# A change to a kernel

A Trainium2 kernel in raw Bass. Each change is traced through the code before it is run; then its result is given, and at the end why.

## The inputs

From the reference program:

~~~python
D_MODEL = 1024
BATCH = 1
SEQ = 1024
DEPTH = 1
DEC_BATCH = 8
DEC_SEQ = 8
PAST_LEN = 4096
PAGE_SIZE = 128
FOX_HEADS = 8
FOX_HEAD_DIM = 64
FOX_WIDTH = FOX_HEADS * FOX_HEAD_DIM
FOX_SCALE = FOX_HEAD_DIM ** -0.5
Q_BLOCK = 128
GLA_HEADS = 4
GLA_DK = D_MODEL // 2 // GLA_HEADS
GLA_DV = D_MODEL // GLA_HEADS
GLA_KW = GLA_HEADS * GLA_DK
GLA_VW = GLA_HEADS * GLA_DV
GLA_RANK = 16
GLA_TAU = 16.0
GLA_CHUNK = 64
EPS = 1e-6
SPLIT_SIZES = (FOX_WIDTH, FOX_WIDTH, FOX_WIDTH, FOX_HEADS, FOX_WIDTH,
               GLA_KW, GLA_KW, GLA_VW, GLA_RANK, GLA_VW,
               D_MODEL, D_MODEL)
SPLIT_POINTS = tuple(int(v) for v in np.cumsum(SPLIT_SIZES)[:-1])
D_IN = int(sum(SPLIT_SIZES))
kernel_name = "fox_gla_parallel_gated_decoder_step"
_drawn_inputs = setup_inputs
def setup_inputs(seed: int = 0) -> dict:
    key = jax.random.key(seed)
    ks = jax.random.split(key, 20)
    n_pages = PAST_LEN // PAGE_SIZE
    n_used = DEC_BATCH * n_pages
    n_phys = n_used + n_used // 4
    f32 = jnp.float32
    nrm = jax.random.normal
    x_prompt = nrm(ks[0], (BATCH, SEQ, D_MODEL), f32)
    x_sample = nrm(ks[1], (DEC_BATCH, DEC_SEQ, D_MODEL), f32)
    cache_k = nrm(ks[2], (DEPTH, n_phys, PAGE_SIZE, FOX_HEADS, FOX_HEAD_DIM), f32)
    cache_v = nrm(ks[3], (DEPTH, n_phys, PAGE_SIZE, FOX_HEADS, FOX_HEAD_DIM), f32)
    cache_logf = jax.nn.log_sigmoid(5.0 + 1.5 * nrm(ks[4], (DEPTH, n_phys, PAGE_SIZE, FOX_HEADS), f32))
    state_gla = 0.5 * nrm(ks[5], (DEPTH, DEC_BATCH, GLA_HEADS, GLA_DK, GLA_DV), f32)
    page_table = jax.random.permutation(ks[6], n_phys)[:n_used].reshape(DEC_BATCH, n_pages).astype(jnp.int32)
    ln_g = 1.0 + 0.05 * nrm(ks[7], (DEPTH, D_MODEL), f32)
    w_in = nrm(ks[8], (DEPTH, D_MODEL, D_IN), f32) * D_MODEL ** -0.5
    fox_b_f = 3.0 + 3.0 * jax.random.uniform(ks[9], (DEPTH, FOX_HEADS), f32)
    q_norm_g = 1.0 + 0.05 * nrm(ks[10], (DEPTH, FOX_HEAD_DIM), f32)
    k_norm_g = 1.0 + 0.05 * nrm(ks[11], (DEPTH, FOX_HEAD_DIM), f32)
    gla_w_a2 = nrm(ks[12], (DEPTH, GLA_RANK, GLA_KW), f32) * GLA_RANK ** -0.5
    gla_b_a = 0.1 * nrm(ks[13], (DEPTH, GLA_KW), f32)
    gla_norm_g = 1.0 + 0.05 * nrm(ks[14], (DEPTH, GLA_DV), f32)
    w_up_a = nrm(ks[15], (DEPTH, FOX_WIDTH, D_MODEL), f32) * FOX_WIDTH ** -0.5
    w_up_b = nrm(ks[16], (DEPTH, GLA_VW, D_MODEL), f32) * GLA_VW ** -0.5
    w_out = nrm(ks[17], (DEPTH, D_MODEL, D_MODEL), f32) * D_MODEL ** -0.5
    return {"x_prompt": x_prompt, "x_sample": x_sample, "cache_k": cache_k, "cache_v": cache_v,
            "cache_logf": cache_logf, "state_gla": state_gla, "page_table": page_table,
            "ln_g": ln_g, "w_in": w_in, "fox_b_f": fox_b_f, "q_norm_g": q_norm_g, "k_norm_g": k_norm_g,
            "gla_w_a2": gla_w_a2, "gla_b_a": gla_b_a, "gla_norm_g": gla_norm_g,
            "w_up_a": w_up_a, "w_up_b": w_up_b, "w_out": w_out}
def setup_inputs(seed=0):
    import zlib
    import numpy as np
    out = dict(_drawn_inputs(seed))
    spreads = {}
    factors = {'cache_logf': 6.767, 'q_norm_g': 8.0, 'gla_norm_g': 3.796}
    for name, (base, spread) in spreads.items():
        noise = np.random.default_rng([zlib.crc32(name.encode()), seed]).standard_normal(out[name].shape)
        drawn = base * np.exp(spread * noise) if base else spread * noise
        out[name] = __import__('jax').numpy.asarray(drawn.astype(out[name].dtype))
    for name, factor in factors.items():
        out[name] = (out[name] * factor).astype(out[name].dtype)
    return out
~~~

## The kernel

This version passes the check below. Parts that the changes do not touch are left out, as marked.

~~~python
from contextlib import ExitStack
import numpy as np
import concourse.bass as bass
from concourse import mybir
F32 = mybir.dt.float32
F32R = mybir.dt.float32r
I32 = mybir.dt.int32
ALU = mybir.AluOpType
ACT = mybir.ActivationFunctionType
AX_X = mybir.AxisListType.X
ds = bass.ds
P = 128
D = 1024
SEQ = 1024
NB, TS = 8, 8
# ... lines 16 to 21 left out
NHP = H // 2
GH, DK, DV = 4, 128, 256
# ... lines 24 to 33 left out
CHUNKS = [(0, 384), (384, 384), (768, 320)]
LASTP = SEQ - CHUNKS[2][0]
TT = SEQ // P
# ... lines 37 to 43 left out
VEC_W = {}
# ... lines 45 to 49 left out
def constants():
# ... lines 51 to 61 left out
    quarter, pair, step = r // 32, r % 32 // TS, r % TS
    ok = (pair < 2) & (s[:, None] // TS == 2 * quarter + pair) & (s[:, None] % TS <= step)
    put("smpmax", np.where(ok, BIG, 0))
    put("smpmin", np.where(ok, -BIG, 0))
    scan = (np.arange(CHUNKS[0][1]) % CH != 0).astype(np.float32)
# ... lines 67 to 78 left out
def sigmoid_act(act, wait, inc, z, g, split=False):
    inc(act.activation(g, z, ACT.Abs), "g_abs")
    wait("g_abs")
    inc(act.activation(g, g, ACT.Exp, scale=-1.0), "g_exp")
    wait("g_exp")
    inc(act.activation(g, g, ACT.Ln, bias=1.0), "g_ln")
    if not split:
        sigmoid_act_end(act, wait, inc, g)
def sigmoid_act_end(act, wait, inc, g):
    wait("g_y")
    inc(act.activation(g, g, ACT.Exp), "g_sig")
def sigmoid_dve(dve, wait, inc, z, g):
    wait("g_ln")
    inc(dve.scalar_tensor_tensor(out=g, in0=z, scalar=0.0, in1=g, op0=ALU.min, op1=ALU.subtract), "g_y")
def fox_gla_step(nc, ins, outs, scratch):
    top = ExitStack()
    with top:
# ... lines 96 to 99 left out
        psum = top.enter_context(nc.psum_tensor("psum", [P, 8 * 512], F32))
        bank = [psum[:, n * 512:(n + 1) * 512] for n in range(8)]
# ... lines 102 to 106 left out
        def vv(name, rows=P, col=0, n=1):
            o, _ = VEC_W[name]
# ... lines 109 to 122 left out
        gates = nc.dram_tensor("tmp_gates", (2 * KT_, P, NT), F32, kind="Internal").ap()
# ... lines 124 to 126 left out
        for kind, x in tile_order() + late:
            sources.append(ins["w_tiles"][w_of["m"] + x if kind == "m" else 4 * NHP + 6 * x + kind])
        sources += [ins["w_up_b"][j] for j in range(KT_)]
        sources += [ins["w_tiles"][4 * NHP + 6 * GH + 2 * KT_ + j] for j in range(KT_)]
        stream = WeightStream(sem, ins["w_tiles"], sources, w_raw, w_hi, w_lo, h_hi, h_lo, bank)
# ... lines 132 to 140 left out
class WeightStream:
    def __init__(self, sem, dram, sources, raw, hi, lo, h_hi, h_lo, bank):
        self.dram, self.sources, self.raw, self.hi, self.lo = dram, sources, raw, hi, lo
        self.h_hi, self.h_lo, self.bank = h_hi, h_lo, bank
# ... lines 145 to 147 left out
        self.hi_set, self.lo_set = sem("w_hi_set"), sem("w_lo_set")
        self.projected = sem("w_projected")
        self.z_read = sem("z_read")
# ... lines 151 to 171 left out
    def load(self, sp, i, n):
        if self.per == 0:
            at = self.base + n + 2
            if at < len(self.sources):
                sp.wait_ge(self.lo_set, upto(0, 0, n + 2, self.base))
                sp.dma_start(self.raw[:], self.sources[at]).then_inc(self.loaded, 16)
# ... lines 178 to 193 left out
    def bank_of(self, n, c):
        return self.bank[self.ring[(3 * n + c) % len(self.ring)]][:, 0:CHUNKS[c][1]]
    def project(self, pe, i, n, c, ks=range(KT_)):
        t0, w = CHUNKS[c]
# ... lines 198 to 201 left out
        out = self.bank_of(n, c)
        for k in ks:
            for a, (wt, h) in enumerate(((self.hi, self.h_hi), (self.hi, self.h_lo), (self.lo, self.h_hi))):
# ... lines 205 to 208 left out
def build_inputs(nc, ins, outs, scratch, sem, sb, bank, con, vec, cc, vv, epsb, gq8, h_hi, h_lo, glr, stream):
    with ExitStack() as ctx:
# ... lines 211 to 228 left out
        x_scaled, x_turned, x_gained, h_hi_set, h_lo_set = (sem(n) for n in
            ("x_scaled", "x_turned", "x_gained", "h_hi_set", "h_lo_set"))
# ... lines 231 to 237 left out
        def tile_of(i, s):
            last = isinstance(i, int) and i == TT // 2
            return i * 2 + s, i, s, NSAMP if last else P, i * (2 * P) + s * P
        def tiles(eng):
# ... lines 242 to 249 left out
        with nc.Block() as block:
            @block.sync
            def _(sp):
# ... lines 253 to 259 left out
                for t, i, s, n, t0 in tiles(sp):
# ... lines 261 to 273 left out
            def _(pool):
# ... lines 275 to 279 left out
            def _(act):
# ... lines 281 to 294 left out
                for t, i, s, n, t0 in tiles(act):
# ... lines 296 to 309 left out
            def _(dve):
# ... lines 311 to 319 left out
                for t, i, s, n, t0 in tiles(dve):
# ... lines 321 to 337 left out
                for c, (t0, n) in enumerate(CHUNKS):
# ... lines 339 to 356 left out
            def _(pe):
# ... lines 358 to 360 left out
                for t, i, s, n, t0 in tiles(pe):
# ... lines 362 to 370 left out
                for c, (t0, n) in enumerate(CHUNKS):
                    for k in range(KT_):
                        for a, (w, h) in enumerate(((w_gate_hi, h_hi), (w_gate_hi, h_lo), (w_gate_lo, h_hi))):
# ... lines 374 to 381 left out
def build_fox(nc, ins, outs, scratch, sem, sb, psum, bank, cc, vv, epsb, gq8, stream, os_fm, q_s, k_s, newb):
# ... lines 383 to 387 left out
    with ExitStack() as ctx:
# ... lines 389 to 408 left out
        names = ("v_turned v_tok_set k_turned k_tok_set squared norm_mm norm_ln norm_inv "
                 "ks_kept g_abs g_exp g_ln g_y g_sig g_used s_mm s_masked s_read exp_set p_turned0 p_turned1 pt0 pt1 pv_mm "
                 "rden_set bc_mm o_scaled o_gated lf_turned2 lf_copied").split()
        S = {n: sem(n) for n in names}
# ... lines 413 to 420 left out
        def W(eng, name, i, per, k):
            eng.wait_ge(S[name], upto(i, per, k))
        def count(m, name):
            m.then_inc(S[name], 1)
        with nc.Block() as block:
            @block.sync
            def _(sp):
# ... lines 428 to 455 left out
            def _(pool):
# ... lines 457 to 467 left out
            def _(act):
# ... lines 469 to 493 left out
                with act.Fori(0, NHP) as i:
                    for n in range(4):
# ... lines 496 to 498 left out
                        for c, (t0, w) in enumerate(CHUNKS):
                            z = stream.bank_of(n, c)
# ... lines 501 to 514 left out
                            if n == G and c == 0:
                                act.wait_ge(stream.projected, stream.chunk(i, n, c))
                                W(act, "g_used", i, 2, 0)
                                sigmoid_act(act, lambda name: W(act, name, i, 3, 1), count, z, eg[:, 0:w])
# ... lines 519 to 524 left out
                    for t in range(TT):
                        if t in (2, 4):
                            c = t // 2
                            sigmoid_act_end(act, lambda name: W(act, name, i, 3, c + 1), count, eg[:, 0:CHUNKS[c][1]])
# ... lines 529 to 535 left out
                        if t in (1, 3):
# ... lines 537 to 539 left out
                            sigmoid_act(act, lambda name: W(act, name, i, 3, c + 1), count, inv[:, c - 1, 0:CHUNKS[c][1]],
                                        eg[:, 0:CHUNKS[c][1]], split=True)
# ... lines 542 to 546 left out
            def _(dve):
# ... lines 548 to 577 left out
                with dve.Fori(0, NHP) as i:
                    for n in range(4):
                        stream.split_lo(dve, i, n)
                        for c, (t0, w) in enumerate(CHUNKS):
                            z = stream.bank_of(n, c)
# ... lines 583 to 603 left out
                            if n == G and c == 0:
                                sigmoid_dve(dve, lambda name: W(dve, name, i, 3, 1), count, z, eg[:, 0:w])
# ... lines 606 to 614 left out
                    for t in range(TT + 1):
# ... lines 616 to 625 left out
                        if t in (1, 3):
                            c = t // 2 + 1
                            w = CHUNKS[c][1]
                            sigmoid_dve(dve, lambda name: W(dve, name, i, 3, c + 1), count, inv[:, c - 1, 0:w], eg[:, 0:w])
                        if t in (2, 4):
                            c = t // 2
                            t0, w = CHUNKS[c]
# ... lines 633 to 655 left out
            def _(pe):
# ... lines 657 to 711 left out
                def norm_sum(i, e):
                    w = CHUNKS[e % 3][1]
# ... lines 714 to 756 left out
SP = HALF // 512
V0, V1, GQ, GK, G0, G1 = range(6)
STAGES = NB + 2
LEAD = 12.0
LIFTED = ("kt", "pt", "pn", "od")
def decode_steps():
    out = []
    for s in range(STAGES):
        a, b = s - 1, s - 2
        has_k, has_a, has_b = s < NB, 0 <= a < NB, 0 <= b < NB
        for m in range(NPG // 4):
            if has_k:
                out += [(("kt", s, 4 * m + j), 0.45) for j in range(4)]
            if m == 0:
                if has_b:
                    out.append((("pt", b, NPG // 4 - 1), 0.25))
                if has_a:
                    out += [(("sc", a, NPG // 4 - 1), 1.0), (("new", a), 0.2), (("soft", a), 0), (("exp", a), 0), (("vn_load", a), 0)]
# ... lines 775 to 781 left out
            if m % 2 == 0 and s:
                out.append((("prep", s * SP + m // 2), 0))
# ... lines 784 to 787 left out
            if has_b:
                out += [((name, b), cost) for at, name, cost in ((1, "out", 0), (2, "od", 0.1)) if at == m]
            if has_a:
                out += [((name, a), cost) for at, name, cost in ((3, "sum", 0), (4, "pn", 0.1), (5, "pnv", 0.2)) if at == m]
    return out
GATES_AT_END = 4
def tile_order():
    out, m = [], 2 * KT_ - GATES_AT_END
    gates = [("m", x) for x in range(m)]
    for i in range(GH):
        mine = gates[m * i // GH:m * (i + 1) // GH]
        out += [(n, i) for n in (V0, V1, GQ, GK, G0)] + mine[:1]
        out += mine[1:] + [(G1, i)] if i < GH - 1 else [(G1, i)] + mine[1:]
    return out
def gla_steps():
    tiles = tile_order()
    at = {tile: n for n, tile in enumerate(tiles)}
    def z(tile):
        return [[(("z", at[tile], c, part), 1.0) for part in range(PARTS)] for c in range(3)]
    def mix(slow, quick):
        out, n = [], len(quick)
        for k, step in enumerate(slow):
            out += [step] + quick[k * n // len(slow):(k + 1) * n // len(slow)]
        return out
    def run_of(run, before):
# ... lines 813 to 825 stand in the diff
        extra |= {(V1, 0, p + 1): [(("vturn", i, 0, p), 0.44)] for p in range(3)}
        extra |= {(GQ, 0, p + 1): [(("vturn", i, 1, p), 0.44)] for p in range(2)}
        extra |= {(G0, 0, p + 1): [(("kturn", i, p), 0.44)] for p in range(3)}
        head, after_k = run_of([(n, i) for n in (V0, V1, GQ, GK)], last)
        body, last = run_of([tile for tile in tiles[at[G0, i]:at[V0, i + 1] if i + 1 < GH else len(tiles)]], after_k)
        cut = next(k for k, (step, _) in enumerate(body) if step == ("z", at[G0, i], 1, 0))
        out.append((("start", i), 0))
        for step in head + body[:cut]:
            out.append(step)
            if step[0][0] == "z":
                n, c, part = step[0][1:]
                out += extra.get((tiles[n][0], c, part), [])
                if states and (n, c) == (at[V0, i], 0):
                    out.append(states.pop(0))
        body = body[cut:]
        cut = next(k for k, (step, _) in enumerate(body) if step[0] == "z" and step[1] == at[G0, i] + 2)
        out += mix([x for t in range(3) for x in chain[t]], body[:cut])
        body = body[cut:]
# ... lines 844 to 854 stand in the diff
    steps, done, placed = [("prep", j) for j in range(SP)] + [("qbd", 0)], LEAD, 0.0
    while placed + gla[0][1] <= done:
        placed += gla[0][1]
        steps.append(gla.pop(0)[0])
    for step, cost in decode:
        steps.append(step)
        done += cost * (work - LEAD) / total
        while gla and placed + gla[0][1] <= done + 0.3:
            placed += gla[0][1]
            steps.append(gla.pop(0)[0])
# ... lines 865 to 871 stand in the diff
    GTS = TT + 1
    NK, NV, SLOTS = 5, 4, 5
    with ExitStack() as ctx:
        wa = sb(ctx, "wa", [P, DK])
        ba = sb(ctx, "ba", [P, 1])
        t1 = sb(ctx, "t1", [P, 384])
        tm = sb(ctx, "tm", [P, 384])
        kdec = sb(ctx, "kdec", [P, NT])
        q_in = sb(ctx, "q_in", [P, NT])
        k_in = sb(ctx, "k_in", [P, NT])
        v_fm = k_in
        b_last = sb(ctx, "b_last", [P, SEQ // CH + NB])
        e_last = sb(ctx, "e_last", [P, SEQ // CH + NB])
        v_tok = sb(ctx, "gv_tok", [P, GTS, DV])
        k_tok = sb(ctx, "gk_tok", [P, GTS, DK])
        gate = sb(ctx, "gate", [P, 2, NT])
        state = sb(ctx, "state", [P, 3, DV])
        att = sb(ctx, "att", [P, P])
        o_n = sb(ctx, "o_n", [P, DV])
        ost = sb(ctx, "ost", [P, 3])
        s0 = sb(ctx, "s0", [P, NB, DV])
# ... lines 893 to 905 left out
        parts = sb(ctx, "parts", [P, SP + 1])
# ... lines 907 to 913 left out
        for names, n in (("dc_mm dc_abs dc_exp dc_ln dc_min dc_y dc_cum", 3), ("v_turned vt_set", 6), ("kd_turned kd_set", 3),
                         ("bl_set", 2), ("eb_set en_set el_set dd_set ed_set ba_set wa_set st_zero", 1), ("kin_set", 3),
                         ("g_abs g_exp g_ln g_y g_sig", 6), ("m_abs m_exp m_ln m_y m_sig", 3), ("g_mul", 6), ("att_mm att_min att_set o_mm", GTS), ("u_mm", TT),
                         ("st_set", 2 * TT), ("ss_set sl_set sr_set on_set ot_mm gated", GTS), ("qd_set", 1), ("kr_set", 1),
# ... lines 918 to 920 left out
            for n_ in names.split():
                per[n_] = n
        S = {n: sem("c_" + n) for n in per}
# ... lines 924 to 932 left out
        steps = schedule()
        tiles = tile_order()
        at = {tile: n for n, tile in enumerate(tiles)}
        m_count = {tile: k for k, tile in enumerate(tile for tile in tiles if tile[0] == "m")}
        def W(eng, name, i, k):
            eng.wait_ge(S[name], upto(i, per[name], k))
        def inc(m, name):
            m.then_inc(S[name], 1)
        def run(eng, handlers):
            for st in steps:
                if st[0] in handlers:
                    handlers[st[0]](*st[1:])
        lift_of, copies = {}, {"act": 0, "dve": 0}
        for st in steps:
# ... lines 947 to 970 left out
        def lift_k(eng, copy, sig, s, p):
            wait_lifted(eng, "kt", s, p)
            W(eng, "sc_mm", 0, s * K_SETS + p // 4 - 1)
            copy(k_t[:, p // 4 % 2, :, p % 4 * PAGE:(p % 4 + 1) * PAGE], quarters(lift_bank("kt", s, p))).then_inc(sig, 1)
        def lift_p(eng, copy, sig, s, g):
            wait_lifted(eng, "pt", s, g)
            W(eng, "pv", 0, s * V_SETS + g - 1)
            copy(p_t[:, g % 2, 0:2 * P], lift_bank("pt", s, g)[:, 0:2 * P]).then_inc(sig, 1)
        rows = [slice(0, HD), slice(HD, P)]
        with nc.Block() as block:
            @block.sync
            def _(sp):
                sp.dma_start(pages[:], ins["page_table"]).then_inc(pg_in, 16)
                sp.wait_ge(pg_in, 16)
                def load(cache, s, p, dst, sig):
                    src = sp.value_load(pages[0:1, s * NPG + p:s * NPG + p + 1], min_val=0, max_val=NPHYS - 1)
                    sp.dma_start(dst, ins[cache][ds(src, 1)].rearrange("o p c -> (o p) c")).then_inc(sig, 16)
# ... lines 988 to 1003 left out
                def z(n, c, part):
                    if c == 1 and part == 1:
# ... lines 1006 to 1010 left out
                run(sp, {"kt": kstep, "pv": vstep, "z": z})
# ... lines 1012 to 1016 left out
            def _(pool):
# ... lines 1018 to 1020 left out
                def prep(j):
# ... lines 1022 to 1024 left out
                        wait_lifted(pool, "pt", (j - SLOTS) // SP, (j - SLOTS) % SP * 2 + 1)
                    s, c = j // SP, j % SP
                    for half in range(2):
                        for h in range(H):
                            r0 = head_row(h, half)
                            src = scratch["bias"][s * H + h:s * H + h + 1, half * HALF + c * 512:half * HALF + (c + 1) * 512]
                            pool.dma_start(sc[r0:r0 + TS, j % SLOTS, :], src.to_broadcast([TS, 512])).then_inc(sc_in[j % SLOTS], 16)
                def vn_load(s):
                    W(pool, "pvn", s, 0)
                    pool.dma_start(vn_raw, outs["v_s"].rearrange("a b t h d -> (a b) t (h d)")[s]).then_inc(vn_in, 16)
                def state_in(i, r):
                    if i:
                        pool.wait_ge(s1_out[r], i * 32)
                    for j in range(2):
                        pool.dma_start(s0[:, r + NHB * j, :], ins["state"][r + NHB * j, i]).then_inc(s0_in[r], 16)
                def att_step(i, t):
                    if t >= TT - NHB:
                        state_in(i, t - (TT - NHB))
                def satt(i):
                    W(pool, "st_set", i, 2 * TT)
                    pool.dma_start(outs["gla_p"][0, 0, i], state[:, 2 * TT % 3, :]).then_inc(st_out, 16)
                def sstate(i, r):
# ... lines 1047 to 1053 stand in the diff
                        W(pool, "m_sig", m_count[tiles[n]], c + 1)
                        pool.dma_start(gates[x, :, t0:t0 + w], tm[:, 0:w]).then_inc(m_out, 16)
                def end(i):
# ... lines 1057 to 1063 stand in the diff
                for r in range(NHB):
                    pool.wait_ge(s1_out[r], GH * 32)
            @block.scalar
            def _(act):
                opened(act, lift_act, *(S[n] for n in ("dc_abs dc_exp dc_ln vt_set kd_set eb_set en_set el_set ed_set g_abs g_exp g_ln g_sig "
                                                       "m_abs m_exp m_ln m_sig ss_set sl_set sr_set qb_set exp2 u_set").split()))
                A = act.activation
                act.wait_ge(pt_zero, 1)
                def copied(out, in_):
                    return A(out, in_, ACT.Copy)
                def qbd(s):
                    W(act, "new_mm", s, 0)
                    act.wait_ge(qbd_zero, 1)
                    now = slice(s * TS, (s + 1) * TS)
                    for half in range(2):
                        inc(copied(q_bd[rows[half], :, 16 + half * TS:16 + (half + 1) * TS], q_s[rows[half], :, now]), "qb_set")
                    inc(copied(kn[:], k_s[:, :, now]), "qb_set")
                def kstep(s, p):
                    if copies_it("act", "kt", s, p):
                        lift_k(act, copied, lift_act, s, p)
                def pstep(s, g):
                    if copies_it("act", "pt", s, g):
                        lift_p(act, copied, lift_act, s, g)
                def exp(s):
                    W(act, "mx3", s, 1)
                    W(act, "dn0", s, 0)
                    for c in range(SP + 1):
                        piece = sc[:, (s * SP + c) % SLOTS, :] if c < SP else sc_new[:, s % 2, 0:TS]
                        inc(A(piece, piece, ACT.Exp, bias=smst[:, 2:3], scale=-1.0, accum_out=parts[:, c:c + 1]), "exp2")
# ... lines 1093 to 1103 left out
                def decay(i, c):
                    w = CHUNKS[c][1]
# ... lines 1106 to 1108 left out
                    W(act, "g_mul", i, 0)
                    inc(A(t1[:, 0:w], bank[2][:, 0:w], ACT.Abs, bias=ba[:]), "dc_abs")
                    W(act, "dc_abs", i, c + 1)
                    inc(A(t1[:, 0:w], t1[:, 0:w], ACT.Exp, scale=-1.0), "dc_exp")
                    W(act, "dc_exp", i, c + 1)
                    inc(A(t1[:, 0:w], t1[:, 0:w], ACT.Ln, bias=1.0), "dc_ln")
                def dec_last(i):
# ... lines 1116 to 1122 left out
                def dec_neg(i):
                    W(act, "v_turned", i, 6)
                    inc(A(k_in[:], kdec[:], ACT.Exp, scale=-1.0 / TAU), "en_set")
                def dec_end(i):
                    W(act, "dd_set", i, 1)
                    inc(A(kdec[:], kdec[:], ACT.Exp, scale=1.0 / TAU), "ed_set")
                def turned(i, dst, half, p, name, mm, k):
                    W(act, mm, i, k + 1)
                    b = bank[(2, 7, 2)[p]]
                    if p < 2:
                        inc(copied(dst[:, 4 * p:4 * p + 4, half * P:(half + 1) * P], b.rearrange("p (t c) -> p t c", t=4)), name)
                    else:
                        inc(copied(dst[0:NSAMP, TT, half * P:(half + 1) * P], b[0:NSAMP, 0:P]), name)
                def vturn(i, n, p):
                    turned(i, v_tok, n, p, "vt_set", "v_turned", 3 * n + p)
                def kturn(i, p):
                    turned(i, k_tok, 0, p, "kd_set", "kd_turned", p)
                def z(n, c, part):
                    if c == 0 and part == 1:
                        stream.split_hi(act, 0, n)
                def evac(n, c):
                    kind, i = tiles[n]
                    w = CHUNKS[c][1]
                    if kind in (G0, G1):
                        e = 3 * (kind - G0) + c
# ... lines 1148 to 1161 stand in the diff
                    inc(A(o_n[:], bank[7][:, DV:2 * DV], ACT.Square, accum_out=ost[:, 0:1]), "ss_set")
                    W(act, "ss_set", i, t + 1)
                    inc(A(ost[:, 1:2], ost[:, 0:1], ACT.Ln, bias=epsb[:], scale=1.0 / DV), "sl_set")
# ... lines 1165 to 1171 stand in the diff
                opened(dve, lift_dve, *(S[n] for n in ("dc_min dc_y dc_cum bl_set dd_set ba_set wa_set st_zero kin_set g_y m_y g_mul att_min "
                                                       "att_set st_set on_set gated qd_set kr_set s1_set s_add n_add "
                                                       "mx1 mx2 mx3 dn0 dn1 dn2 dn3").split()))
                dve.memset(q_bd[:], 0.0).then_inc(qbd_zero, 1)
                dve.memset(wa[:], 0.0).then_inc(wa_zero, 1)
                dve.wait_ge(wa_zero, 1)
                dve.wait_ge(qbd_zero, 1)
                dve.wait_ge(pt_zero, 1)
                T = dve.tensor_tensor
                def kstep(s, p):
                    if copies_it("dve", "kt", s, p):
                        lift_k(dve, dve.tensor_copy, lift_dve, s, p)
                def pstep(s, g):
                    if copies_it("dve", "pt", s, g):
                        lift_p(dve, dve.tensor_copy, lift_dve, s, g)
                def low(s, a, b):
                    return sc_new[:, s % 2, TS + a:TS + b]
                def sstep(s, n):
                    if n % 2:
                        c = n // 2
                        dst = sc[:, (s * SP + c) % SLOTS, :]
# ... lines 1193 to 1212 left out
                def total(s):
                    W(dve, "exp2", s, SP + 1)
                    inc(dve.tensor_reduce(smst[:, 4:5], parts[:], AX_X, ALU.add), "dn0")
# ... lines 1216 to 1239 left out
                def decay(i, c):
                    t0, w = CHUNKS[c]
# ... lines 1242 to 1247 left out
                    inc(T(y, y, t1[:, 0:w], ALU.subtract), "dc_y")
# ... lines 1249 to 1253 left out
                def dec_last(i):
# ... lines 1255 to 1258 left out
                def dec_diff(i):
                    W(dve, "bl_set", i, 2)
                    W(dve, "eb_set", i, 1)
                    W(dve, "en_set", i, 1)
                    T(main, b_last[:, 0:np_].unsqueeze(2).to_broadcast([P, np_, CH]), main, ALU.subtract)
                    inc(T(tail, b_last[:, np_:].unsqueeze(2).to_broadcast([P, NB, TS]), tail, ALU.subtract), "dd_set")
                def z(n, c, part):
                    if c == 0 and part == 1:
                        stream.split_lo(dve, 0, n)
                def evac(n, c):
                    kind, i = tiles[n]
                    t0, w = CHUNKS[c]
                    zb = stream.bank_of(n, c)
                    dve.wait_ge(stream.projected, stream.chunk(0, n, c))
                    if kind in (V0, V1):
                        W(dve, "v_turned", i, 3 * kind)
                        W(dve, "att_mm", i, 0)
                        dve.tensor_copy(v_fm[:, t0:t0 + w], zb).then_inc(stream.z_read, 1)
                    if kind == GQ:
                        W(dve, "eb_set", i, 1)
                        dve.scalar_tensor_tensor(out=q_in[:, t0:t0 + w], in0=zb, scalar=DK ** -0.5, in1=q_in[:, t0:t0 + w],
                                                 op0=ALU.mult, op1=ALU.mult).then_inc(stream.z_read, 1)
                    if kind == GK:
# ... lines 1282 to 1296 stand in the diff
                    if kind == G0:
                        inc(T(out, zb, sig, ALU.mult), "g_mul")
                        dve.sem_inc(stream.z_read, 1)
                    if kind == G1:
                        T(sig, zb, sig, ALU.mult).then_inc(stream.z_read, 1)
                        dve.wait_ge(stream.z_read, stream.chunk(0, n, c))
                        W(dve, "gated", i, GTS if c == 2 else 3 * c + 3)
                        inc(T(out, out, sig, ALU.mult), "g_mul")
                def att_mask(i, t, w, hi, lo):
                    W(dve, "att_mm", i, t + 1)
                    W(dve, "o_mm", i, t)
                    inc(T(att[0:w], bank[7][0:w, 0:P], cc(hi, w), ALU.min), "att_min")
                    W(dve, "att_min", i, t + 1)
                    inc(T(att[0:w], att[0:w], cc(lo, w), ALU.max), "att_set")
                def att_step(i, t):
                    att_mask(i, t, P, "glamax", "glamin")
                def u_step(i, t):
                    W(dve, "u_mm", i, t + 1)
                    if t == 0:
                        W(dve, "el_set", i, 1)
                        W(dve, "st_zero", i, 1)
                        if i:
                            dve.wait_ge(st_out, i * 16)
                    for j in range(2):
                        c = 2 * t + j
                        W(dve, "st_set", i, c)
                        inc(dve.scalar_tensor_tensor(out=state[:, (c + 1) % 3, :], in0=state[:, c % 3, :], scalar=e_last[:, c:c + 1],
                                                     in1=bank[(2, 7)[j]][:, 0:DV], op0=ALU.mult, op1=ALU.add), "st_set")
                def o_norm(i, t):
                    W(dve, "sr_set", i, t + 1)
                    W(dve, "ot_mm", i, t)
                    inc(dve.tensor_scalar(o_n[:], bank[7][:, DV:2 * DV], ost[:, 2:3], None, ALU.mult), "on_set")
                def og(i, t):
                    W(dve, "ot_mm", i, t + 1)
                    if i:
                        dve.wait_ge(og_out, i * 16)
                    W(dve, "g_mul", i, min(t // 3, 2) + 1)
                    for j in range(2):
                        turned = bank[2][:, DV + j * P:DV + (j + 1) * P]
                        dst = gate[:, j, t * P:min((t + 1) * P, NT)]
                        if t == TT:
                            dst = spread(dst)
                            turned = turned.rearrange("p (r c) -> p r c", r=NHB)[:, :, 0:2 * TS]
                        if j == 0:
                            dve.scalar_tensor_tensor(out=dst, in0=turned, scalar=vv("gla_g", P, j), in1=dst, op0=ALU.mult, op1=ALU.mult)
                        else:
                            inc(dve.tensor_scalar(dst, turned, vv("gla_g", P, j), None, ALU.mult), "gated")
                def satt(i):
                    dve.wait_ge(zero_set, 1)
                    W(dve, "o_mm", i, 0)
                    src = spread(q_in[:, SEQ:NT])
                    for n, pairs in enumerate(((0,), (1,), (0, 1))):
                        for j in pairs:
                            m = dve.tensor_copy(q_sp[:, n, :, j * TS:(j + 1) * TS], src[:, :, j * TS:(j + 1) * TS])
                    inc(m, "qd_set")
                    att_mask(i, TT, NSAMP, "smpmax", "smpmin")
                    W(dve, "su_mm", i, 0)
                    for r in range(NHB):
                        m = dve.tensor_scalar(k_row[:, r, :], k_tok[0:NSAMP, TT, :], cc("rowmask", NSAMP)[:, r:r + 1], None, ALU.mult)
                    inc(m, "kr_set")
                def sstate(i, r):
                    W(dve, "su_mm", i, r + 1)
                    for j in range(2):
                        c = SEQ // CH + r + NHB * j
# ... lines 1361 to 1369 stand in the diff
                MM = pe.matmul
                def kstep(s, p):
                    a = s * NPG + p
                    pe.wait_ge(k_in_page[a % NK], 16 * (a // NK + 1))
                    wait_bank(pe, "kt", s, p)
                    for hp in range(NHP):
                        m = pe.transpose(lift_bank("kt", s, p)[:, hp * P:(hp + 1) * P], k_page[a % NK][:, hp * P:(hp + 1) * P], cc("ident"))
                    m.then_inc(lifted, 1)
                def sstep(s, n):
                    half = n % 2
                    for p in range(4 * n, 4 * n + 4):
                        wait_copied(pe, "kt", s, p)
                    if half == 0:
                        W(pe, "s_add", s, n // 2)
                    if n == 0:
                        W(pe, "qb_set", s, 3)
                        W(pe, "n_add", s, 0)
                    stream.pass_waits(pe)
                    for hp in range(NHP):
                        m = MM(bank[5][32 * hp:32 * hp + 32, :], q_bd[:, hp, 16 * (1 - half):16 * (1 - half) + 32], k_t[:, n % 2, hp, :],
                               start=(half == 0), stop=(half == 1))
                    inc(m, "sc_mm")
# ... lines 1392 to 1438 left out
                def decay(i, c):
                    t0, w = CHUNKS[c]
# ... lines 1441 to 1443 left out
                    W(pe, "gated", i, 0)
                    stream.pass_waits(pe)
                    inc(MM(bank[2][:, 0:w], wa[:], glr[:, t0:t0 + w], start=True, stop=True), "dc_mm")
                def turn(i, src, p, name, done, k):
                    W(pe, done, i, k - 1)
                    if p == 0:
                        W(pe, "dc_min", i, 3)
                        W(pe, "gated", i, 0)
# ... lines 1452 to 1456 left out
                def vturn(i, n, p):
                    pe.wait_ge(stream.z_read, stream.chunk(0, at[(V0, V1)[n], i], 2))
                    W(pe, "vt_set", i, 3 * n + p - 1)
                    turn(i, v_fm, p, "v_turned", "vt_set", 3 * n + p)
                def kturn(i, p):
                    pe.wait_ge(stream.z_read, stream.chunk(0, at[GK, i], 2))
                    W(pe, "vt_set", i, 6)
                    turn(i, kdec, p, "kd_turned", "kd_set", p)
                def z(n, c, part):
                    stream.project(pe, 0, n, c, range(part * KT_ // PARTS, (part + 1) * KT_ // PARTS))
                def att_step(i, t):
# ... lines 1468 to 1474 left out
                def u_step(i, t):
                    W(pe, "att_min", i, t + 1)
                    W(pe, "gated", i, t)
# ... lines 1478 to 1481 left out
                def o_step(i, t):
# ... lines 1483 to 1485 left out
                    MM(o, att[:], v_tok[:, t, :], start=True, stop=False, skip_group_check=True)
# ... lines 1487 to 1491 left out
                def og(i, t):
                    W(pe, "on_set", i, t + 1)
                    stream.pass_waits(pe)
                    for j in range(2):
                        m = pe.transpose(bank[2][:, DV + j * P:DV + (j + 1) * P], o_n[:, j * P:(j + 1) * P], cc("ident"))
                    inc(m, "ot_mm")
                def satt(i):
                    W(pe, "gated", i, TT)
# ... lines 1500 to 1503 left out
                def so(i):
# ... lines 1505 to 1507 left out
                    MM(o, att[0:NSAMP], v_tok[0:NSAMP, TT, :], start=True, stop=False, skip_group_check=True)
# ... lines 1509 to 1516 left out
                def sstate(i, r):
                    W(pe, "s1_set", i, 2 * r)
                    if r == 0:
                        W(pe, "kr_set", i, 1)
                        W(pe, "gated", i, GTS)
# ... lines 1522 to 1526 left out
                run(pe, {"kt": kstep, "sc": sstep, "new": new, "pt": pstep, "pv": vstep, "pn": pn, "pnv": pnv, "od": od, "decay": decay,
                         "vturn": vturn, "kturn": kturn, "z": z, "att": att_step, "u": u_step, "o": o_step, "og": og,
                         "satt": satt, "so": so, "sstate": sstate, "sog": lambda i: og(i, TT)})
def build_merge(nc, ins, outs, scratch, gates, sem, sb, bank, con, cc, stream, os_fm):
# ... lines 1531 to 1533 left out
    with ExitStack() as ctx:
# ... lines 1535 to 1542 left out
        tm = con[:, P:P + 384]
        per = {"m_abs": 3, "m_exp": 3, "m_ln": 3, "m_y": 3, "m_sig": 3, "a_mm": 3, "a_read": 3, "m_set": 3, "m_hi": 3, "m_lo": 3,
               "y_turned": 3, "y_set": 3}
        S = {n: sem("d_" + n) for n in per}
# ... lines 1547 to 1560 left out
        def W(eng, name, i, k):
            eng.wait_ge(S[name], upto(i, per[name], k))
        def inc(m, name):
            m.then_inc(S[name], 1)
# ... lines 1565 to 1569 left out
        with nc.Block() as block:
            @block.sync
            def _(sp):
# ... lines 1573 to 1631 left out
            def _(pool):
                for n in range(NG):
                    for c, (t0, w) in enumerate(CHUNKS):
# ... lines 1635 to 1638 left out
                        pool.dma_start(gates[first + n, :, t0:t0 + w], tm[:, 0:w]).then_inc(m_out, 16)
                for j in range(KT_ - 1):
                    for c, (t0, w) in enumerate(CHUNKS):
# ... lines 1642 to 1646 left out
            def _(act):
                opened(act, *(S[n] for n in ("m_abs", "m_exp", "m_ln", "m_sig", "m_hi")))
                act.activation(fox_o[:, :, SEQ:NT], os_fm[:], ACT.Copy).then_inc(os_in, 1)
                for n in range(NG):
                    for c, (t0, w) in enumerate(CHUNKS):
# ... lines 1652 to 1658 left out
                        sigmoid_act(act, lambda name: W(act, "m" + name[1:], n, c + 1), lambda m, name: inc(m, "m" + name[1:]),
                                    stream.bank_of(n, c), tm[:, 0:w])
                        if c == 0:
                            stream.split_hi(act, 0, n)
                for j in range(KT_):
                    for c, (t0, w) in enumerate(CHUNKS):
# ... lines 1665 to 1668 left out
                for j in range(KT_):
                    s = j % 2
                    for c, (t0, w) in enumerate(CHUNKS):
# ... lines 1672 to 1674 left out
                        act.activation(y_fm[s][:, t0:t0 + w], stream.bank_of(OUT + j, c), ACT.Copy).then_inc(stream.z_read, 1)
# ... lines 1676 to 1678 left out
            def _(dve):
                opened(dve, *(S[n] for n in ("m_y", "a_read", "m_set", "y_set")))
                for n in range(NG):
                    for c, (t0, w) in enumerate(CHUNKS):
# ... lines 1683 to 1685 left out
                        sigmoid_dve(dve, lambda name: W(dve, "m" + name[1:], n, c + 1), lambda m, name: inc(m, "m" + name[1:]),
                                    stream.bank_of(n, c), tm[:, 0:w])
# ... lines 1688 to 1691 left out
                for j in range(KT_):
                    for c, (t0, w) in enumerate(CHUNKS):
# ... lines 1694 to 1725 left out
            def _(pe):
# ... lines 1727 to 1734 left out
                for j in range(KT_):
                    s = (UP + j) % 2
                    pe.wait_ge(up_in[j % 2], 16 * (j // 2 + 1))
                    for c, (t0, w) in enumerate(CHUNKS):
# ... lines 1739 to 1747 left out
                        for k in range(NBR):
                            for a, (wt, v) in enumerate(((stream.hi, o_hi), (stream.hi, o_lo), (stream.lo, o_hi))):
# ... lines 1750 to 1752 left out
                def turn_y(j, tiles):
                    for t in tiles:
# ... lines 1755 to 1781 left out
def diag(flat, step, n):
    return bass.AP(flat.tensor, flat.offset, [list(flat.ap[0]), [step, n], [1, TS]])
# ... lines 1784 to 1786 left out
def kernel(x_prompt, x_sample, cache_k, cache_v, cache_logf, state_gla, page_table, ln_g, w_in, fox_b_f,
           q_norm_g, k_norm_g, gla_w_a2, gla_b_a, gla_norm_g, w_up_a, w_up_b, w_out):
    import concourse.bacc as bacc
    from concourse.bass_utils import run_bass_kernel_spmd as run
# ... lines 1791 to 1793 left out
    at = dict(zip(("fq", "fk", "fv", "ff", "fg", "gq", "gk", "gv", "glr", "gg", "ma", "mb"),
                  np.concatenate([[0], np.cumsum((FW, FW, FW, H, FW, GH * DK, GH * DK, GH * DV, RANK, GH * DV, D))])))
    wo = np.asarray(w_out)[0].reshape(KT_, P, D).transpose(1, 0, 2)
    def tile(name, j):
        if name == "w_out":
            return wo[:, :, j * P:(j + 1) * P]
        c = at[name] + j * P
        return w[:, :, c:c + P]
    order = [(n, j) for j in range(NHP) for n in ("fv", "fk", "fq", "fg")]
    order += [t for g in range(GH) for t in (("gv", 2 * g), ("gv", 2 * g + 1), ("gq", g), ("gk", g),
                                             ("gg", 2 * g), ("gg", 2 * g + 1))]
    order += [(n, j) for j in range(KT_) for n in ("ma", "mb")]
    order += [("w_out", j) for j in (*range(KT_), 0, 1)]
# ... lines 1807 to 1816 left out
    arrays = {
        "x_prompt": x_prompt, "x_sample": x_sample, "const": constants(), "vecs": vecs,
        "w_ff": w[:, :, at["ff"]:at["ff"] + H], "w_lr": w[:, :, at["glr"]:at["glr"] + RANK],
        "w_tiles": np.stack([tile(n, j) for n, j in order]),
# ... lines 1821 to 1829 left out
    for name, a in arrays.items():
        a = f(a)
        feeds[f"in_{name}"] = a
        ins[name] = nc.dram_tensor(f"in_{name}", a.shape, mybir.dt.from_np(a.dtype), kind="ExternalInput").ap()
    for name, shape in _OUTS.items():
        outs[name] = nc.dram_tensor(f"out_{name}", shape, F32, kind="ExternalOutput").ap()
    scratch = {name: nc.dram_tensor(f"tmp_{name}", shape, F32, kind="Internal").ap() for name, shape in
# ... lines 1837 to 1839 left out
    r = run(nc, [feeds], core_ids=[0]).results[0]
# ... lines 1841 to 1843 left out
~~~

## The check

Each version is built for the chip and then run in the instruction-level simulator with its race detector on. The run must end, and the outputs must be finite and agree with the reference within bounds. A version can fail by a data race, a semaphore race, a deadlock, NaN or inf, wrong values, a read of memory that it has not written, or a refusal by the build. The simulator fills memory that was never written with NaN and refuses most reads of bytes that still belong to an earlier tile. The race detector takes semaphore waits and drains, with what follows from them, as order. Queue order serves between TensorE's matmuls and transposes, except in the row-tile case below; on another engine it does not order a compute instruction's write after an earlier compute instruction's read, whatever the distance. It also counts as data races, when nothing orders them, two engines on one PSUM bank and 32-partition quadrant, reads included; two matmuls from different row tiles of one tiling mode into one bank and quadrant; and two Pool instructions in which different Q7 cores both read or both write the same 16 partitions, the cores being counted from each operand's start partition. A wait on an engine's compute instruction covers its earlier compute instructions. Most reads of SBUF or PSUM bytes last written under another tensor's name are refused, padding included.

## Change 1, to the kernel above

~~~diff
--- before.py
+++ after.py
@@ -813,13 +813,16 @@
         out, last = [], before
         for tile in run:
             for c, parts in enumerate(z(tile)):
-                out += parts[:1] + ([(("evac", *last), 0)] if last else []) + parts[1:]
+                out += parts[:1] + ([(("evac", *last), 0)] if last else [])
+                gated = last and tiles[last[0]][0] in (G0, G1, "m")
+                for k, part in enumerate(parts[1:]):
+                    out += [part] + ([((("ev_y", "ev_z")[k], *last), 0)] if gated and k < 2 else [])
                 last = (at[tile], c)
         return out, last
     out, states, last = [], [], None
     for i in range(GH):
-        chain = [[((name, i, t), cost) for name, cost in (("att", 0.3), ("u", 0.55), ("o", 1.0), ("og", 0.25))] for t in range(TT)]
-        sample = [(("satt", i), 0.3), (("so", i), 1.3), (("sog", i), 0.25)]
+        chain = [[((name, i, t), cost) for name, cost in (("att", 0.3), ("u", 0.55), ("o", 1.0), ("on", 0), ("og", 0.25))] for t in range(TT)]
+        sample = [(("satt", i), 0.3), (("so", i), 1.3), (("son", i), 0), (("sog", i), 0.25)]
         extra = {(V0, 1, 0): [(("decay", i, 0), 0.7)], (V0, 1, 2): [(("decay", i, 1), 0.7)], (V0, 2, 0): [(("decay", i, 2), 0.7)],
                  (V0, 2, 2): [(("dec_last", i), 0)], (GQ, 0, 3): [(("vturn", i, 1, 2), 0.44), (("dec_neg", i), 0)],
                  (GQ, 1, 1): [(("dec_diff", i), 0)], (GQ, 1, 3): [(("dec_end", i), 0)]}
@@ -844,11 +847,11 @@
         if i < GH - 1:
             out += mix([x for t in range(3, TT) for x in chain[t]] + sample, body)
         else:
-            cut = next(k for k, (step, _) in enumerate(body) if step == ("evac", at[G1, i], 2))
+            cut = next(k for k, (step, _) in enumerate(body) if step == ("ev_z", at[G1, i], 2))
             out += mix([x for t in range(3, TT) for x in chain[t]] + sample, body[:cut])
             out += mix(body[cut:], [(("sstate", i, r), 0.55) for r in range(NHB)])
         states = [(("sstate", i, r), 0.55) for r in range(NHB)]
-    return out + [(("evac", *last), 0)]
+    return out + [((name, *last), 0) for name in ("evac", "ev_y", "ev_z")]
 def schedule():
     decode, gla = decode_steps(), gla_steps()
     total, work = sum(c for _, c in decode), sum(c for _, c in gla)
@@ -865,7 +868,7 @@
     steps += [step for step, _ in gla]
     order = tile_order()
     for i in range(GH):
-        last = max(k for k, step in enumerate(steps) if step == ("sog", i) or step[0] == "evac" and order[step[1]] in ((G0, i), (G1, i)))
+        last = max(k for k, step in enumerate(steps) if step == ("sog", i) or step[0] == "ev_z" and order[step[1]] in ((G0, i), (G1, i)))
         steps.insert(last + 1, ("end", i))
     return steps
 def build_gla(nc, ins, outs, scratch, gates, sem, sb, psum, bank, cc, vv, epsb, stream, os_fm, q_s, k_s, newb, glr):
@@ -1047,7 +1050,7 @@
                     W(pool, "s1_set", i, 2 * r + 2)
                     for j in range(2):
                         pool.dma_start(outs["gla_s"][0, r + NHB * j, i], s0[:, r + NHB * j, :]).then_inc(s1_out[r], 16)
-                def evac(n, c):
+                def gate_out(n, c):
                     kind, x = tiles[n]
                     if kind == "m":
                         t0, w = CHUNKS[c]
@@ -1057,7 +1060,7 @@
                     W(pool, "gated", i, GTS)
                     W(pool, "g_mul", i, 6)
                     pool.dma_start(scratch["ogla"][i], gate[:]).then_inc(og_out, 16)
-                run(pool, {"prep": prep, "vn_load": vn_load, "att": att_step, "satt": satt, "sstate": sstate, "evac": evac, "end": end})
+                run(pool, {"prep": prep, "vn_load": vn_load, "att": att_step, "satt": satt, "sstate": sstate, "ev_z": gate_out, "end": end})
                 pool.wait_ge(m_out, 16 * 3 * len(m_count))
                 pool.wait_ge(st_out, GH * 16)
                 pool.wait_ge(og_out, GH * 16)
@@ -1148,14 +1151,22 @@
                         act.wait_ge(stream.projected, stream.chunk(0, n, c))
                         W(act, "dc_y", i, 3)
                         W(act, "g_mul", i, e)
-                        sigmoid_act(act, lambda name: W(act, name, i, e + 1), inc, stream.bank_of(n, c), t1[:, 0:w])
+                        sigmoid_act(act, lambda name: W(act, name, i, e + 1), inc, stream.bank_of(n, c), t1[:, 0:w], split=True)
                     if kind == "m":
                         x = m_count[tiles[n]]
                         act.wait_ge(stream.projected, stream.chunk(0, n, c))
                         if 3 * x + c:
                             act.wait_ge(m_out, 16 * (3 * x + c))
                         sigmoid_act(act, lambda name: W(act, "m" + name[1:], x, c + 1), lambda m, name: inc(m, "m" + name[1:]),
-                                    stream.bank_of(n, c), tm[:, 0:w])
+                                    stream.bank_of(n, c), tm[:, 0:w], split=True)
+                def ev_y(n, c):
+                    kind, i = tiles[n]
+                    w = CHUNKS[c][1]
+                    if kind == "m":
+                        x = m_count[tiles[n]]
+                        sigmoid_act_end(act, lambda name: W(act, "m" + name[1:], x, c + 1), lambda m, name: inc(m, "m" + name[1:]), tm[:, 0:w])
+                    else:
+                        sigmoid_act_end(act, lambda name: W(act, name, i, 3 * (kind - G0) + c + 1), inc, t1[:, 0:w])
                 def ostat(i, t):
                     W(act, "o_mm", i, t + 1)
                     W(act, "ot_mm", i, t)
@@ -1165,7 +1176,7 @@
                     W(act, "sl_set", i, t + 1)
                     inc(A(ost[:, 2:3], ost[:, 1:2], ACT.Exp, scale=-0.5), "sr_set")
                 run(act, {"qbd": qbd, "kt": kstep, "pt": pstep, "pn": pn, "exp": exp, "out": out, "decay": decay, "dec_last": dec_last,
-                          "dec_neg": dec_neg, "dec_end": dec_end, "vturn": vturn, "kturn": kturn, "z": z, "evac": evac, "o": ostat,
+                          "dec_neg": dec_neg, "dec_end": dec_end, "vturn": vturn, "kturn": kturn, "z": z, "evac": evac, "ev_y": ev_y, "o": ostat,
                           "so": lambda i: ostat(i, TT)})
             @block.vector
             def _(dve):
@@ -1282,15 +1293,24 @@
                         W(dve, "ed_set", i, 1)
                         inc(T(k_in[:, t0:t0 + w], zb, k_in[:, t0:t0 + w], ALU.mult), "kin_set")
                         T(kdec[:, t0:t0 + w], zb, kdec[:, t0:t0 + w], ALU.mult).then_inc(stream.z_read, 1)
+                def ev_y(n, c):
+                    kind, i = tiles[n]
+                    w = CHUNKS[c][1]
+                    zb = stream.bank_of(n, c)
                     if kind == "m":
                         x = m_count[tiles[n]]
                         sigmoid_dve(dve, lambda name: W(dve, "m" + name[1:], x, c + 1), lambda m, name: inc(m, "m" + name[1:]), zb, tm[:, 0:w])
                         W(dve, "m_y", x, c + 1)
                         dve.sem_inc(stream.z_read, 1)
+                    else:
+                        sigmoid_dve(dve, lambda name: W(dve, name, i, 3 * (kind - G0) + c + 1), inc, zb, t1[:, 0:w])
+                def ev_z(n, c):
+                    kind, i = tiles[n]
+                    t0, w = CHUNKS[c]
+                    zb = stream.bank_of(n, c)
                     if kind in (G0, G1):
                         e = 3 * (kind - G0) + c
                         sig, out = t1[:, 0:w], gate[:, kind - G0, t0:t0 + w]
-                        sigmoid_dve(dve, lambda name: W(dve, name, i, e + 1), inc, zb, sig)
                         W(dve, "g_sig", i, e + 1)
                         if i:
                             dve.wait_ge(og_out, i * 16)
@@ -1361,9 +1381,9 @@
                         inc(dve.scalar_tensor_tensor(out=s0[:, r + NHB * j, :], in0=s0[:, r + NHB * j, :], scalar=e_last[:, c:c + 1],
                                                      in1=bank[(2, 7)[j]][:, 0:DV], op0=ALU.mult, op1=ALU.add), "s1_set")
                 run(dve, {"sum": total, "kt": kstep, "pt": pstep, "sc": sstep, "soft": soft, "od": od, "start": start,
-                          "decay": decay, "dec_last": dec_last, "dec_diff": dec_diff, "z": z, "evac": evac, "att": att_step,
-                          "u": u_step, "o": o_norm, "og": og, "satt": satt,
-                          "sstate": sstate, "so": lambda i: o_norm(i, TT), "sog": lambda i: og(i, TT)})
+                          "decay": decay, "dec_last": dec_last, "dec_diff": dec_diff, "z": z, "evac": evac, "ev_y": ev_y, "ev_z": ev_z, "att": att_step,
+                          "u": u_step, "on": o_norm, "og": og, "satt": satt,
+                          "sstate": sstate, "son": lambda i: o_norm(i, TT), "sog": lambda i: og(i, TT)})
             @block.tensor
             def _(pe):
                 opened(pe, lifted, *(S[n] for n in ("dc_mm v_turned kd_turned att_mm o_mm u_mm ot_mm su_mm sc_mm new_mm pv pvn").split()))
~~~

### Trace

1. The diff in order.
- `run_of`: after a tile kind G0, G1 or "m", `ev_y` and `ev_z` follow parts 1 and 2 of the next chunk. `evac` stays after part 0.
- `chain` and `sample` gain `on` and `son`, at cost 0.
- The last group's cut is now `("ev_z", at[G1, i], 2)`, and the tail returns three steps.
- `end` is placed after the last `ev_z` or `sog`.
- Pool: `gate_out` runs on `ev_z` (`tm`, `m_sig`, `m_out`).
- Scalar: both sigmoids are split, and `ev_y` does the final Exp on `t1` or `tm`.
- Vector: `ev_y` takes the min/subtract, `ev_z` the gate multiplies; `o_norm` moves from `o` to `on`.

2. Generator shape. `extra` has key `(GQ, 0, 3)`, so PARTS is at least 4 and `parts[1:]` has at least three entries. Both `k < 2` insertions therefore always happen. A gated chunk at four parts gives: z0, evac, z1, ev_y, z2, ev_z, z3. The first chunk has `last` None, so `gated` is falsy. All three steps of chunk k lie inside chunk k+1, before the next evac. The final chunk gets its three from the return line. Nothing is dropped or doubled.

3. Does each wait inside the split find its producer? Scalar `evac` raises `g_abs`, `g_exp`, `g_ln`. Vector `ev_y` waits `g_ln` at e+1 and raises `g_y`. Scalar `ev_y` waits `g_y` and raises `g_sig`. Vector `ev_z` waits `g_sig` at e+1 and raises `g_mul`. For i=0, G0, c=0, each is at its first raise; for G1, c=2, e=5 and each is at its sixth. No `g_*` name is raised twice for a chunk. For "m" the same holds with the `m_` names, and the argument stays c+1.

4. Can `t1` be overwritten between `evac` and `ev_z`? The next gate chunk's Abs waits `W(act, "g_mul", i, e)`, so the prior multiply is complete. `decay` also writes `t1`: its first is at `(V0, 1, 0)`, while G1 chunk 2 of the former group finishes its `ev_z` after part 2 of V0 chunk 0. It also has `W(act, "g_mul", i, 0)`, i.e. the 6i gate multiplies of the earlier groups. "m" chunks use `tm`, not `t1`. Order in the list and the semaphore agree.

5. Does `tm` stay intact until its DMA has read it? Pool `gate_out` waits `m_sig` at c+1, which the Exp in `ev_y` raises. The next Abs on `tm` waits `m_out` at 16·(3x+c). For x=0, c=1 that is 16, supplied by Pool's `ev_z` of c=0, listed earlier. For x=11, c=2, it waits 560 = 16·35, and the final `m_out` total is 16·36. The DMA is closed off by its full increments, as the Trainium skill's page "DMA: Bandwidth & Descriptors" requires.

6. Is a PSUM bank released early or in the wrong order? `z_read` is raised at `evac` for V, GQ and GK, at `ev_y` for "m", at `ev_z` for gates. The three steps precede the following chunk's evac, so increments remain in chunk order. The "m" release follows `W(dve, "m_y", ...)`; Scalar's read of the bank precedes `m_ln`, already waited. For gates the last bank read is the multiply in `ev_z`, and the release follows it as before. The project's wait lines are left out; chunk k releases before z part 0 of k+2 in the list, so a ring of two banks has no cyclic wait. Vector and Scalar do not read the bank together: `g_ln` separates Abs from the Vector read.

7. Does `og` precede the `g_mul` it needs on its own engine? `W(dve, "g_mul", i, min(t // 3, 2) + 1)` at t=0 needs G0 chunk 0. The first mix has slow = 15 entries, quick = 5 chunks × 7 = 35. The first `og` is slow index 4, emitted after quick[:9]. `ev_z` of G0 chunk 0 is quick index 5, so it precedes. With eight parts, quick is 55, 4·55//15 = 14, and index 5 still precedes. t=3 to 8 run in the second mix, after G0 chunks 1 and 2 have finished `ev_z` (inside G0 chunk 2 and the following "m" chunk 0).

8. The reverse dependency: `ev_z` of G1 waits `gated` at 3, 6 and 9. For i=3 the second mix holds G1's chunks plus part of the next tile: 21+5 = 26 quick, 29 slow. c=0 needs t=0..2, all from the first mix. c=1 is quick index 19; `og` t=5 is slow index 14, emitted after quick[:12]. c=2 is at the cut, after all slow entries including `sog`. For i<3, quick is 63, c=1 has index 61, and `og` t=5 follows quick[:30]; c=2 falls in the next head, after `sog`. A cyclic wait is absent here.

9. Cut and `end`. In group 3 tiles follow G1, so `("ev_z", at[G1,3], 2)` exists in `body`. `end` waits `gated` 9 and `g_mul` 6, both raised by steps no later than its insertion point. The next group's `ev_z` of G0 waits `og_out` 16i from that `end`, which is earlier. The `sstate` steps now fall among `ev_y` and `ev_z`; they need `gated` 9 and touch `s0` and banks 2 and 7, not `t1`. Their PE side is unaffected by `g_mul`.

10. `o_norm` delayed to `on`. Scalar `ostat` still runs at `o`, writes `o_n` and `ost`, and raises `sr_set`; `on` waits `sr_set` at t+1, so the write of `o_n` follows the Square. Could PE overwrite bank 7 columns DV:2DV, or write its bank while Vector reads? PE's `og` waits `on_set` at t+1, and `u` waits `gated` at t. The next `att` on PE follows that `og` in queue, behind the `on_set` wait. Between `o` and `on` only z, evac, ev and decode steps are listed; `kturn` and `sstate` sit outside the chain. `son` goes before `sog`, with t=8, likewise.

11. Neighbours. `split_hi` and `split_lo` at z part 1 now stand between `evac` and `ev_y`. Their bodies are left out. They prepare weights, and `load` ties them through `lo_set`; the printed lines give them no dependence on `ev_z`. The choice of lift copier is also built from `steps` in left-out lines; the list is static and shared by every engine.

12. Names and legality. `ev_y` defines `w`, `zb`, `x`; `ev_z` defines `t0`, `w`, `zb`, `e`, `sig`, `out`. For "m", `ev_z` on Vector does nothing. Operands and engines are as formerly; Pool touches no PSUM. No tensor or semaphore is added.

13. Weighing. The riskiest new access is Vector's delayed read of the projection bank and `t1` in `ev_z`; it is closed by `z_read` being raised only afterwards and by `g_mul` before the next Abs. The mutual waits of `og` and `ev_z` come out in order at the closest margin. The left-out split and ring lines are the remaining doubt. The forecast is a pass.

Verdict before the run: it passes the check (chance of passing: 87 in 100).

### Result

The version failed with a data race.

~~~text
PsumBankConflict: PSUM bank conflict (core 0): PE WRITE(psum) and the earlier DVE READ(psum) both use PSUM bank 0, partitions 0-31, and nothing orders them: the earlier instruction is DVE instruction #569 and engine PE is only synchronized with DVE instructions through #567.
Prior Instruction I-14053 : DVE TensorTensor wait:S[c_g_sig]>=2 out=[dt.float32@gate_set:[[2176, 128], [1, 384]]] in=[dt.float32@psum_set:[[4096, 128], [1, 384]], dt.float32@t1_set:[[384, 128], [1, 384]]] op=AluOpType.mult  update:S[c_g_mul]++1
Current Instruction I-17003 :  PE Matmult wait:S[z_read]>=62 out=[dt.float32@psum_set:[[4096, 128], [1, 320]]] in=[dt.float32r@h_hi_set+768:[[8704, 128], [1, 320]], dt.float32r@w_hi_set:[[2048, 128], [1, 128]]] start_tensor_calc=True stop_tensor_calc=False tile_size=(128, 128) tile_position=(0, 0) 
~~~

## Trying a fix

The message sets a PE write of bank 0 against the read of that bank by DVE #569, the multiply `inc(T(out, zb, sig, ALU.mult), "g_mul")`. Its wait `c_g_sig>=2` and its write at the start of `gate_set` make it i=0, G0, chunk 0. PE waits `z_read>=62`, which likely counts that chunk: 48 earlier chunks, then 3·4+1, and the 1 that `opened` adds. In that branch `dve.sem_inc(stream.z_read, 1)` is a sequencer step after the multiply, with no wait on it, so the count can rise while #569 still reads; PE is covered only through #567. The line is old. Moving the multiply into `ev_z` likely took it out from under a later PE wait on DVE work that had covered it. The release must follow the multiply's completion, as the "m" branch does with `m_y`. Mending the release serves every user of the bank; G1 already attaches `z_read` to its reader.

~~~diff
--- before.py
+++ after.py
@@ -1317,4 +1317,5 @@
                     if kind == G0:
                         inc(T(out, zb, sig, ALU.mult), "g_mul")
+                        W(dve, "g_mul", i, e + 1)
                         dve.sem_inc(stream.z_read, 1)
                     if kind == G1:
~~~

Vector now waits for its own multiply before raising `z_read`, so a PE wait that counts the release also covers the bank read. For G0, `e` is the chunk, and that multiply brings `g_mul` to the value the wait asks for, so the wait cannot hang and no total changes. What remains is an access that the old schedule ordered by accident, such as bank 7 during the delayed `on`, or something in the left-out lift lines. That doubt is moderate. Chance of passing: 83 in 100.

The patched version passed the check.

The run confirms that the added wait, tested alone, clears the conflict on bank 0; the patched version was not run on a chip. It cures the fault and keeps the whole split. It gives up only Vector's freedom to issue past its own G0 multiply before that finishes. That `z_read>=62` counts this chunk, and that a later wait had covered it, were guesses at left-out lines, which the pass does not prove.

## Why change 1 failed

The rule that decides the case comes from the check's text and the Trainium skill's page on PSUM. An increment that the sequencer executes by itself does not signal that an earlier engine instruction is complete, unless a wait or a drain before it covers that instruction, and PE writing a bank and quadrant while DVE reads it is a collision. Before the change some other chain of waits, direct or through another engine, likely ordered the same two accesses; the printed lines do not pin down which. A chip is exposed too; not run.

The trace in hindsight. Step 6 went wrong. It said of the gates that "the last bank read is the multiply in `ev_z`, and the release follows it as before". That took queue position for completion, and closed on resemblance to the passing code. Step 13 repeated it: `z_read` "being raised only afterwards".

Step 6 quoted the "m" branch's `W(dve, "m_y", ...)` before its release, yet did not ask why the G0 branch has no such wait. The order of the G0 read before PE's write therefore depended on other waits in the schedule, which this diff rearranges.

Step 6 also argued from "a ring of two banks", a length that no printed line gives. The message's 320-wide write at `h_hi_set+768` is a chunk 2. With a plain two-bank ring the next writer after chunk 0 of tile 4 would be chunk 2 of tile 4, which is 320 wide, as in the message.

To carry over. When a change moves steps in a schedule, check every bare `sem_inc` that frees a PSUM bank or another buffer. Unless other waits order the next writer after the reader, it needs before it an explicit drain or a wait that covers the reader's completion, for example one on the reader itself or on a later compute instruction of its engine. Otherwise the increment belongs on such an instruction.
